# A change to a kernel

A Trainium2 kernel in raw Bass. Each change is traced through the code before it is run; then its result is given, and at the end why.

## The inputs

From the reference program:

~~~python
D_MODEL = 1024
BATCH = 1
SEQ = 1024
DEPTH = 1
CTX_LEN = 256
GRID_W = 64
N_MIXERS = 4
GROUP_WIDTH = D_MODEL // N_MIXERS
HEAD_DIM = 64
N_HEADS = GROUP_WIDTH // HEAD_DIM
CHUNK = 64
CONV_K = 3
GLA_GATE_RANK = 16
GLA_GATE_NORM = 16.0
RWKV_DECAY_RANK = 32
RWKV_A_RANK = 32
RWKV_G_RANK = 64
RWKV_GN_EPS = 64e-5
SSM_STATE = 128
SSM_GROUPS = 2
SSM_HPG = N_HEADS // SSM_GROUPS
SSM_XBC = GROUP_WIDTH + 2 * SSM_GROUPS * SSM_STATE
N_EXPERTS = 64
TOP_K = 8
EXPERT_DIM = 256
SHARED_DIM = 256
ROUTED_SCALE = 2.5
MOE_BLOCK = 128
RMS_EPS = 1e-6
IN_SPLITS = (
    GROUP_WIDTH, GROUP_WIDTH, GROUP_WIDTH, GROUP_WIDTH, GLA_GATE_RANK, GLA_GATE_RANK,
    GROUP_WIDTH, GROUP_WIDTH, GROUP_WIDTH, RWKV_DECAY_RANK, RWKV_DECAY_RANK, RWKV_A_RANK, RWKV_G_RANK,
    GROUP_WIDTH, SSM_XBC, N_HEADS, N_HEADS,
    3 * GROUP_WIDTH, GROUP_WIDTH, N_HEADS, N_HEADS, N_HEADS, N_HEADS,
)
IN_WIDTH = sum(IN_SPLITS)
kernel_name = "hymba_style_bidir_hybrid_moe_block"
~~~

The reference program's inputs, by name, type and shape:

~~~text
x: float32 [1, 1024, 1024]
c: float32 [1, 1024]
ctx: float32 [1, 256, 1024]
c_ctx: float32 [1024]
norm1_g: float32 [1, 1024]
norm2_g: float32 [1, 1024]
w_mod: float32 [1, 1024, 6144]
b_mod: float32 [1, 6144]
w_in: float32 [1, 1024, 4056]
w_out: float32 [1, 1024, 1024]
gla_gate_w2: float32 [1, 2, 16, 256]
gla_gate_b: float32 [1, 2, 256]
gla_norm_g: float32 [1, 256]
rwkv_w_w2: float32 [1, 2, 32, 256]
rwkv_w0: float32 [1, 2, 256]
rwkv_a_w2: float32 [1, 32, 256]
rwkv_a0: float32 [1, 256]
rwkv_g_w2: float32 [1, 64, 256]
rwkv_k_k: float32 [1, 256]
rwkv_k_a: float32 [1, 256]
rwkv_r_k: float32 [1, 4, 64]
rwkv_ln_g: float32 [1, 256]
rwkv_ln_b: float32 [1, 256]
ssm_conv_w: float32 [1, 3, 3, 768]
ssm_conv_b: float32 [1, 768]
ssm_A_log: float32 [1, 2, 4]
ssm_dt_bias: float32 [1, 2, 4]
ssm_D: float32 [1, 4]
ssm_norm_g: float32 [1, 256]
dn_conv_w: float32 [1, 3, 3, 768]
dn_A_log: float32 [1, 2, 4]
dn_dt_bias: float32 [1, 2, 4]
dn_norm_g: float32 [1, 256]
router_w: float32 [1, 1024, 64]
router_bias: float32 [1, 64]
exp_w_gate: float32 [1, 64, 1024, 256]
exp_w_up: float32 [1, 64, 1024, 256]
exp_w_down: float32 [1, 64, 256, 1024]
sh_w_gate: float32 [1, 1024, 256]
sh_w_up: float32 [1, 1024, 256]
sh_w_down: float32 [1, 256, 1024]
final_norm_g: float32 [1024]
~~~

## The kernel

This version passes the check below. Parts that the changes do not touch are left out, as marked.

~~~python
import concourse.bass as bass
from concourse import mybir
from contextlib import ExitStack
F32 = mybir.dt.float32
I32 = mybir.dt.int32
U32 = mybir.dt.uint32
ALU = mybir.AluOpType
ACT = mybir.ActivationFunctionType
AX = mybir.AxisListType
P = 128
D = 1024
KC = D // P
SEQ, CTX = 1024, 256
XT, CT = SEQ // P, CTX // P
NT = XT + CT
TOK = NT * P
GW = 256
NH, HD = 4, 64
GRID = 64
ROWS = SEQ // GRID
RMS_EPS = 1e-6
# ... lines 22 to 27 stand in the diff
C_Z, C_XBC, C_DT = 1984, 2240, 3008
D_QKV, D_Z, D_BA = 3016, 3784, 4040
class Carve:
    def __init__(self, arena, at):
        self.arena, self.at = arena, at
    def take(self, *shape):
        n = 1
        for s in shape:
            n *= s
        view = self.arena[:, self.at:self.at + n]
        self.at += n
        assert self.at <= self.arena.shape[1], ("SBUF is full", self.at)
        if len(shape) == 2:
            view = view.rearrange("p (a b) -> p a b", a=shape[0])
        elif len(shape) == 3:
            view = view.rearrange("p (a b c) -> p a b c", a=shape[0], b=shape[1])
        elif len(shape) == 4:
            view = view.rearrange("p (a b c d) -> p a b c d", a=shape[0], b=shape[1], c=shape[2])
        return view
def hold(eng, sem, value):
    eng.wait_ge(sem, value)
    if not isinstance(value, int):
        eng.nop(nofuse=True)
class Chain:
    def __init__(self, eng, sem):
        self.eng, self.sem, self.n, self.shift = eng, sem, 0, 0
# ... lines 54 to 77 left out
class Phase:
    def __init__(self, nc):
        self.nc, self.held = nc, []
# ... lines 81 to 91 left out
def constants(nc, k, ctx):
    made = ctx.semaphore("constants_made")
    v0 = ctx.semaphore("constants_base")
    with nc.Block() as block:
        @block.gpsimd
        def _(pool):
# ... lines 98 to 104 left out
            for buf, op, base, cm, step, fill in (
# ... lines 106 to 108 left out
                nc.gpsimd.affine_select(out=buf, in_=buf, compare_op=op, fill=fill, base=base,
                                        pattern=[[step, P]], channel_multiplier=cm).then_inc(made, 1)
# ... lines 111 to 121 left out
            TT = nc.gpsimd.tensor_tensor
# ... lines 123 to 139 left out
def modulation(nc, k, ctx, cr, c, c_ctx, w_mod, b_mod, norm1_g, norm2_g):
    sem = lambda n: ctx.semaphore(n)
    loaded, gates_b, act_in = sem("mod_vectors_loaded"), sem("mod_gate_bias_loaded"), sem("silu_ready")
# ... lines 143 to 149 left out
    W = cr.take(2, KC, D)
    PC, PG = k.ps[0], k.ps[1:3]
    wv = w_mod[0].rearrange("(p c) (s n) -> s p c n", c=KC, s=6)
    with nc.Block() as block:
        @block.sync
        def _(sp):
            sp.dma_start(cc[:, 0, :], c.rearrange("a (p c) -> p (a c)", c=KC)).then_inc(loaded, 16)
            sp.dma_start(cc[:, 1, :], c_ctx.rearrange("(p c) -> p c", c=KC)).then_inc(loaded, 16)
            sp.dma_start(bcol, b_mod.rearrange("a (s p c) -> p (a s) c", s=6, c=KC)).then_inc(loaded, 16)
            sp.dma_start(gcol[:, 0, :], norm1_g.rearrange("a (p c) -> p (a c)", c=KC)).then_inc(loaded, 16)
            sp.dma_start(gcol[:, 1, :], norm2_g.rearrange("a (p c) -> p (a c)", c=KC)).then_inc(loaded, 16)
            for n, s in enumerate((2, 5)):
                sp.dma_start(k.gate[n], b_mod[0:1, s * D:(s + 1) * D].to_broadcast([P, D])).then_inc(gates_b, 16)
            for s in range(6):
                if s >= 2:
                    sp.wait_ge(done, s - 1)
                sp.dma_start(W[:, s % 2], wv[s]).then_inc(w_in[s % 2], 16)
        @block.scalar
        def _(act):
            act.wait_ge(loaded, 80)
            nc.scalar.activation(sc, cc, ACT.Silu).then_inc(act_in, 1)
# ... lines 171 to 192 left out
        def _(dve):
            chain = Chain(dve, vch)
            dve.wait_ge(gates_b, 32)
            for n, s in enumerate((2, 5)):
                dve.wait_ge(done, s + 1)
                for half in range(2):
                    g = k.gate[n][:, half * 512:(half + 1) * 512]
                    nc.vector.tensor_tensor(g, g, PG[half][:, 0:512], ALU.add).then_inc(gateout, 1)
            dve.wait_ge(loaded, 80)
# ... lines 202 to 205 left out
            for n, (sh, scl) in enumerate(((0, 1), (3, 4))):
                for j in range(2):
# ... lines 208 to 211 left out
                    nc.vector.tensor_copy(k.add_col[n][j], modc[:, sh, :, j]).then_inc(colout, 1)
            dve.wait_ge(colout, 6)
def normed_hidden(nc, k, ctx, cr, x, ctx_in):
    sem = lambda n: ctx.semaphore(n)
    x_in = [sem("x_even_loaded"), sem("x_odd_loaded")]
    sq, xn_ready, turned, vch = sem("squares_summed"), sem("xn_ready"), sem("x_turned"), sem("norm_chain")
    out = [sem("h_written_by_act"), sem("h_written_by_dve")]
    X = cr.take(2, D)
    XN = cr.take(2, D)
# ... lines 221 to 226 left out
    with nc.Block() as block:
        @block.sync
        def _(sp):
            for t in range(NT):
                if t >= 2:
                    sp.wait_ge(xn_ready, t - 1)
                sp.dma_start(X[:, t % 2], tiles[t]).then_inc(x_in[t % 2], 16)
        @block.scalar
        def _(act):
            for t in range(NT + 1):
# ... lines 237 to 242 left out
                if t >= 1:
                    u = t - 1
                    j = 1 if u < CT else 0
                    act.wait_ge(turned, u + 1)
                    for c in range(KC // 2):
                        nc.scalar.activation(k.hT[:, c, u * P:(u + 1) * P],
                                             k.ps[4 * (u % 2) + c // 4][:, (c % 4) * P:(c % 4 + 1) * P], ACT.Identity,
                                             bias=k.add_col[0][j][:, c:c + 1],
                                             scale=k.mul_col[0][j][:, c:c + 1]).then_inc(out[0], 1)
        @block.vector
        def _(dve):
            chain = Chain(dve, vch)
            for t in range(NT + 1):
                if t < NT:
# ... lines 257 to 259 left out
                    if t >= 2:
                        dve.wait_ge(turned, t - 1)
                    nc.vector.tensor_scalar(XN[:, t % 2], X[:, t % 2], ri[:, t % 2], None,
                                            ALU.mult).then_inc(xn_ready, 1)
                if t >= 1:
                    u = t - 1
                    j = 1 if u < CT else 0
                    dve.wait_ge(turned, u + 1)
# ... lines 268 to 273 left out
        def _(pe):
            for t in range(NT):
# ... lines 276 to 282 left out
                last.then_inc(turned, 1)
def project(nc, k, ctx, cr, w_in, name, groups):
    sem = lambda n: ctx.semaphore(name + n)
# ... lines 286 to 288 left out
    W = cr.take(2, KC, 512)
# ... lines 290 to 341 left out
def gla(nc, k, ctx, cr, w_in, gate_w2, gate_b, norm_g, y_dram):
    sem = lambda n: ctx.semaphore("gla_" + n)
# ... lines 344 to 399 left out
    cr = Carve(cr.arena, top)
# ... lines 401 to 403 left out
    S, SM, UL, tmp = (cr.take(2, 2, HD) for _ in range(4))
# ... lines 405 to 409 left out
    at = lambda i, stage, d, n: i * (2 * n) + (2 * stage + d + 1)
# ... lines 411 to 417 left out
    ps = [k.ps[6 + d][:, GW:2 * GW] for d in range(2)]
    with nc.Block() as block:
# ... lines 420 to 455 left out
        def _(act):
            act.wait_ge(qt_zero, 1)
            with act.Fori(0, NT) as i:
# ... lines 459 to 462 left out
                for d in range(2):
                    hold(act, pe_s, at(i, TURN, d, NPE))
                    turned = pt[d].rearrange("p (n m) -> p n m", n=4)
# ... lines 466 to 501 left out
def head_norm_gate(nc, k, ctx, cr, name, O, G, norm_g, y_dram, m):
    sem = lambda n: ctx.semaphore(name + "_post_" + n)
    gain_in, silu, ready, written, vch = sem("gain_loaded"), sem("silu"), sem("ready"), sem("written"), sem("chain")
# ... lines 505 to 507 left out
    Y = cr.take(XT, GW)
# ... lines 509 to 532 left out
def conv_silu(nc, k, ctx, cr, name, U, C, T, conv_w, conv_b, turned):
    sem = lambda n: ctx.semaphore(name + "_conv_" + n)
    w_in, w_turned, w_out, acc, silu, tr = (sem("w_loaded"), sem("w_turned"), sem("w_ready"), sem("sum_done"),
                                            sem("silu_done"), sem("token_tile_ready"))
    out = [sem("token_tile_out_by_act"), sem("token_tile_out_by_dve")]
    vch = sem("chain")
# ... lines 539 to 541 left out
    WC = cr.take(rows)
    per = 4 if len(turned) == 4 else 3
    jobs = [(t, a) for t in range(NT) for a in range(0, len(turned), per)]
    with nc.Block() as block:
# ... lines 546 to 600 left out
        def _(act):
            for ct in range(n_ct):
                act.wait_ge(acc, ct // 2 + 1)
                bias = 0.0 if conv_b is None else WC[:, 9 * n_ct + ct:9 * n_ct + ct + 1]
                nc.scalar.activation(C[:, ct, :], C[:, ct, :], ACT.Silu, bias=bias).then_inc(silu, 1)
            leave(act, nc.scalar.copy, 0)
def decay_rates(nc, k, ctx, cr, name, raw, dt_bias, a_log, DT, A, beta_raw, BETA):
    sem = lambda n: ctx.semaphore(name + "_rate_" + n)
    par_in, v_ready, ea, ex, w_ready, ln, vch = (sem("loaded"), sem("abs_ready"), sem("exp_a_ready"),
                                                 sem("exp_ready"), sem("one_plus_ready"), sem("ln_ready"), sem("chain"))
    n = NT * 2 * NH
    bias, al = cr.take(2 * NH), cr.take(2 * NH)
# ... lines 613 to 648 left out
def mamba(nc, k, ctx, cr, w_in, conv_w, conv_b, a_log, dt_bias, d_skip, norm_g, y_dram):
    sem = lambda n: ctx.semaphore("ssm_" + n)
# ... lines 651 to 653 left out
    RAW, DT, A = (cr.take(NT, 2 * NH) for _ in range(3))
# ... lines 655 to 660 left out
    cr = Carve(cr.arena, top)
# ... lines 662 to 667 left out
    S, tmp, tmp2 = cr.take(2, GW), cr.take(2, GW), cr.take(2, GW)
# ... lines 669 to 672 left out
    at = lambda i, stage, d, n: i * (2 * n) + (2 * stage + d + 1)
# ... lines 674 to 753 left out
    cr = Carve(cr.arena, top)
    par_in, silu, ready, written, vch2 = (sem("post_loaded"), sem("post_silu"), sem("post_ready"), sem("post_written"),
                                          sem("post_chain"))
    gain, dsk = cr.take(GW), cr.take(NH)
    Y, SQ, GS = (cr.take(XT, GW) for _ in range(3))
# ... lines 759 to 788 left out
class Inverse:
    NPE, NACT, NDVE = 10, 6, 7
    LINKS = 0
    def __init__(self, nc, k, sem, cr, banks):
        self.nc, self.k, self.b = nc, k, banks
        self.D, self.DT, self.Y, self.X, self.T1, self.N = (cr.take(2, NH, P) for _ in range(6))
        self.NL = {b: cr.take(2, NH, P) for b in (32, 64, 128)}
        self.pe_s, self.act_s, self.dve_s, self.pool_s = (sem("inv_pe_stage"), sem("inv_act_stage"),
                                                         sem("inv_dve_stage"), sem("inv_pool_stage"))
    @staticmethod
    def at(i, stage, d, n):
        return i * (2 * n) + (2 * stage + d + 1)
# ... lines 801 to 808 left out
        at, prod = self.at, self.products
# ... lines 810 to 839 left out
        for after, what in ((0, ((self.D, 0),)), (1, ((self.D, 0),)), (2, ((self.D, 0),)),
                            (4, ((self.X, 0), (self.T1, 1))), (6, ((self.T1, 1),)), (8, ((self.T1, 1),))):
# ... lines 842 to 848 left out
        for after, what in ((0, ("DT",)), (1, ("DT", "Y")), (2, ("Y",)), (3, ("Y",)), (5, ("Y", "X")),
                            (7, ("Y", "X")), (9, ("Y",))):
# ... lines 851 to 866 left out
def deltanet(nc, k, ctx, cr, w_in, conv_w, a_log, dt_bias, norm_g, y_dram):
    sem = lambda n: ctx.semaphore("dn_" + n)
    T = cr.take(NT, 3 * GW)
    Z = cr.take(NT, GW)
    BA, DT, G, BETA = (cr.take(NT, 4 * NH), cr.take(NT, 2 * NH), cr.take(NT, 2 * NH), cr.take(NT, 2 * NH))
# ... lines 872 to 879 left out
    cr = Carve(cr.arena, top)
# ... lines 881 to 897 left out
    cr = Carve(cr.arena, top)
# ... lines 899 to 908 left out
    S, t2 = cr.take(2, 2, HD), cr.take(2, 2, HD)
# ... lines 910 to 914 left out
    at = lambda i, stage, d, n: i * (2 * n) + (2 * stage + d + 1)
    tile = lambda i, d: i if d == 0 else (NT + 1 - i) % NT
    hv = heads
    with nc.Block() as block:
# ... lines 919 to 969 left out
        def _(act):
            act.wait_ge(zeroed, 2)
            with act.Fori(0, NT) as i:
                for d in range(2):
                    hold(act, pe_s, at(i, TURN, d, NPE))
                    b2, b3 = heads(bank(d, 2)), heads(bank(d, 3))
# ... lines 976 to 987 left out
        def _(dve):
# ... lines 989 to 992 left out
            with dve.Fori(0, NT) as i:
# ... lines 994 to 1014 left out
                for d in range(2):
# ... lines 1016 to 1018 left out
                    STT = nc.vector.scalar_tensor_tensor
# ... lines 1020 to 1046 left out
def rwkv(nc, k, ctx, cr, low, w_in, w_w2, w0, a_w2, a0, g_w2, k_k, k_a, r_k, ln_g, ln_b, y_dram):
    sem = lambda n: ctx.semaphore("rwkv_" + n)
# ... lines 1049 to 1137 left out
    cr = Carve(cr.arena, top)
    O = cr.take(2, NT, GW)
    after = cr.at
# ... lines 1141 to 1149 left out
    S, t2 = cr.take(2, 2, HD), cr.take(2, 2, HD)
# ... lines 1151 to 1155 left out
    at = lambda i, stage, d, n: i * (2 * n) + (2 * stage + d + 1)
    tile = lambda i, d: i if d == 0 else (NT + 1 - i) % NT
    with nc.Block() as block:
# ... lines 1159 to 1237 left out
        def _(dve):
# ... lines 1239 to 1242 left out
            with dve.Fori(0, NT) as i:
                chain.enter(i, 4)
                TT, STT = nc.vector.tensor_tensor, nc.vector.scalar_tensor_tensor
# ... lines 1246 to 1284 left out
    cr = Carve(cr.arena, after)
    par_in, ready, written, pch = sem("post_loaded"), sem("post_ready"), sem("post_written"), sem("post_chain")
    lg, lb, rk = (cr.take(GW) for _ in range(3))
    Y, SQ, BO = (cr.take(XT, GW) for _ in range(3))
    ss, rs, rt = (cr.take(XT * NH) for _ in range(3))
    hv3 = lambda b: b.rearrange("p t (h d) -> p (t h) d", d=HD)
    with nc.Block() as block:
# ... lines 1292 to 1299 left out
        def _(dve):
            chain = Chain(dve, pch)
            TT = nc.vector.tensor_tensor
            R = lambda n: RKV[:, CT:, n * GW:(n + 1) * GW]
# ... lines 1304 to 1325 left out
def mixed_out(nc, k, ctx, cr, x, w_out, y_dram, xn_dram, X1, HT):
    sem = lambda n: ctx.semaphore("mix_" + n)
    w_in, y_in, x_in = sem("w_loaded"), [sem("y_even"), sem("y_odd")], [sem("x_even"), sem("x_odd")]
    yt, mm, xt = sem("y_turned"), sem("product_done"), sem("xn_turned")
    ya, yd, x1, sq, xn, ha, hd, st, vch = (sem("yT_by_act"), sem("yT_by_dve"), sem("x1_ready"), sem("squares"),
                                           sem("xn_ready"), sem("h_by_act"), sem("h_by_dve"), [sem("xn_even_stored"), sem("xn_odd_stored")],
                                           sem("chain"))
    W = cr.take(KC, D)
    Y, X, YT, XN, junk = (cr.take(2, D) for _ in range(5))
    ss, rs, ri = (cr.take(2, 1) for _ in range(3))
    rt = cr.take(1)
    ps = k.ps
    with nc.Block() as block:
        @block.sync
        def _(sp):
            for t in range(XT):
                if t >= 2:
                    sp.wait_ge(yt, t - 1)
                sp.dma_start(Y[:, t % 2], y_dram[t * P:(t + 1) * P, :]).then_inc(y_in[t % 2], 16)
                if t == 0:
                    sp.dma_start(W, w_out[0].rearrange("(p c) n -> p c n", c=KC)).then_inc(w_in, 16)
                if t >= 2:
                    sp.wait_ge(x1, t - 1)
                sp.dma_start(X[:, t % 2], x[0, t * P:(t + 1) * P, :]).then_inc(x_in[t % 2], 16)
                if t >= 1:
                    sp.wait_ge(xn, t)
                    sp.dma_start(xn_dram[(t - 1) * P:t * P, :], XN[:, (t - 1) % 2]).then_inc(st[(t - 1) % 2], 16)
            sp.wait_ge(xn, XT)
            sp.dma_start(xn_dram[(XT - 1) * P:XT * P, :], XN[:, (XT - 1) % 2]).then_inc(st[(XT - 1) % 2], 16)
# ... lines 1355 to 1357 left out
        def _(pe):
            pe.wait_ge(w_in, 16)
            for t in range(XT + 1):
                if t < XT:
# ... lines 1362 to 1366 left out
                    pe.wait_ge(ya, t + 1)
                    pe.wait_ge(yd, t + 1)
# ... lines 1369 to 1387 left out
        def _(act):
            for t in range(XT + 1):
                if t < XT:
# ... lines 1391 to 1393 left out
                    nc.scalar.copy(YT[:, t % 2, 0:512], ps[0][:, :]).then_inc(ya, 1)
                if t >= 1:
# ... lines 1396 to 1401 left out
                    for c in range(KC // 2):
                        last = nc.scalar.activation(HT[:, c, u * P:(u + 1) * P], ps[4][:, c * P:(c + 1) * P],
                                                    ACT.Identity, bias=k.add_col[1][0][:, c:c + 1],
                                                    scale=k.mul_col[1][0][:, c:c + 1])
                    last.then_inc(ha, 1)
        @block.vector
        def _(dve):
            chain = Chain(dve, vch)
            for t in range(XT + 1):
                if t < XT:
# ... lines 1412 to 1414 left out
                    nc.vector.tensor_copy(YT[:, t % 2, 512:], ps[1][:, :]).then_inc(yd, 1)
                if t >= 1:
# ... lines 1417 to 1423 left out
                    nc.vector.tensor_tensor(X1[:, u], X1[:, u], X[:, u % 2], ALU.add).then_inc(x1, 1)
# ... lines 1425 to 1427 left out
                    if u >= 2:
                        dve.wait_ge(st[u % 2], 16 * (u // 2))
# ... lines 1430 to 1437 left out
def shared_and_scores(nc, k, ctx, cr, HT, router_w, router_b, wg, wu, wd, ACC, SC, SB):
    sem = lambda n: ctx.semaphore("shared_" + n)
    r_in, b_in, gu_in, d_in = sem("router_loaded"), sem("bias_loaded"), sem("gate_up_loaded"), sem("down_loaded")
    lg, sc, up, sil, hid, dn, vch = (sem("logits_ready"), sem("scores_ready"), sem("up_done"), sem("silu_done"),
                                     sem("hidden_ready"), sem("down_done"), sem("chain"))
    out = [sem("out_by_act"), sem("out_by_dve")]
    RW, RB = cr.take(KC, NE), cr.take(NE)
    WG, WU, WD = cr.take(KC, ED), cr.take(KC, ED), cr.take(2, D)
    HID = cr.take(2, SEQ)
    SG = cr.take(2, 512)
    kc = lambda w: w.rearrange("(p c) n -> p c n", c=KC)
    with nc.Block() as block:
        @block.sync
        def _(sp):
            sp.dma_start(RW, kc(router_w[0])).then_inc(r_in, 16)
            sp.dma_start(RB, router_b[0:1, :].to_broadcast([P, NE])).then_inc(b_in, 16)
            sp.dma_start(WG, kc(wg[0])).then_inc(gu_in, 16)
            sp.dma_start(WU, kc(wu[0])).then_inc(gu_in, 16)
            sp.dma_start(WD, wd[0].rearrange("(p c) n -> p c n", c=2)).then_inc(d_in, 16)
        @block.tensor
        def _(pe):
# ... lines 1459 to 1464 left out
            pe.wait_ge(gu_in, 32)
            for n in range(4):
                f, a = n // 2, (n % 2) * 512
                if n >= 2:
                    pe.wait_ge(hid, n - 1)
# ... lines 1470 to 1473 left out
                last.then_inc(up, 1)
            pe.wait_ge(d_in, 16)
            pe.wait_ge(hid, 4)
            for n in range(2 * XT):
                t, half = n // 2, n % 2
                if n >= 4:
                    pe.wait_ge(out[n % 2], (n - 4) // 2 + 1)
                for f in range(2):
                    last = nc.tensor.matmul(k.ps[1 + n % 4][:, :], HID[:, f, t * P:(t + 1) * P],
                                            WD[:, f, half * 512:(half + 1) * 512], start=(f == 0), stop=(f == 1))
                last.then_inc(dn, 1)
        @block.scalar
        def _(act):
            act.wait_ge(lg, 1)
            nc.scalar.activation(SC, k.ps[0][:, :].rearrange("p (t e) -> p t e", e=NE), ACT.Sigmoid).then_inc(sc, 1)
            for n in range(4):
                act.wait_ge(up, n + 1)
                if n >= 2:
                    act.wait_ge(hid, n - 1)
                nc.scalar.activation(SG[:, n % 2], k.ps[1 + 2 * (n % 2)][:, :], ACT.Silu).then_inc(sil, 1)
            for n in range(0, 2 * XT, 2):
                act.wait_ge(dn, n + 1)
                nc.scalar.copy(ACC[:, n // 2, 0:512], k.ps[1 + n % 4][:, :]).then_inc(out[0], 1)
        @block.vector
        def _(dve):
            chain = Chain(dve, vch)
            dve.wait_ge(sc, 1)
            dve.wait_ge(b_in, 16)
            chain(nc.vector.tensor_tensor(SB, SC, each(RB, XT), ALU.add))
            for n in range(4):
                f, a = n // 2, (n % 2) * 512
                dve.wait_ge(sil, n + 1)
                nc.vector.tensor_tensor(HID[:, f, a:a + 512], SG[:, n % 2], k.ps[2 + 2 * (n % 2)][:, :],
                                        ALU.mult).then_inc(hid, 1)
# ... lines 1508 to 1514 stand in the diff
        sem("rows_ready"), sem("block_ends_counted"), sem("block_experts_turned"), sem("buffer_zeroed"),
        sem("ids_scattered"), sem("ids_loaded"), sem("ids_as_float"), sem("ids_turned"))
    M, W, RK, DS, R, SEL = (cr.take(XT, NE) for _ in range(6))
    RNK = cr.take(XT, NE)
    TOT = cr.take(XT, NE)
    T8 = cr.take(XT, 8)
    OFF, CNT, NB, END, ST, c1 = (cr.take(NE) for _ in range(6))
    ONE = cr.take(NE)
    den = cr.take(XT)
# ... lines 1524 to 1530 stand in the diff
    flat = lambda b: b.rearrange("p t e -> p (t e)")
    with nc.Block() as block:
        @block.gpsimd
        def _(pool):
            nc.gpsimd.memset(Z, 0).then_inc(zero, 1)
            nc.gpsimd.iota(TK, [[P, XT]], base=0, channel_multiplier=1).then_inc(tok, 1)
            nc.gpsimd.iota(BI, [[0, 1]], base=0, channel_multiplier=1).then_inc(tok, 1)
# ... lines 1538 to 1540 left out
            for t in range(XT):
                for s in range(TOPK):
                    nc.gpsimd.indirect_dma_start(
                        out=buf_dram, out_offset=bass.IndirectOffsetOnAxis(ap=DST[:, t, s:s + 1], axis=0),
                        in_=TK[:, t:t + 1], in_offset=None).then_inc(scat, 16)
            pool.wait_ge(scat, 16 * XT * TOPK)
        @block.sync
        def _(sp):
            sp.wait_ge(zero, 1)
            sp.dma_start(buf_dram.rearrange("(a b) o -> a (b o)", a=P), Z).then_inc(zeroed, 16)
            sp.wait_ge(scat, 16 * XT * TOPK)
            sp.dma_start(IL, buf_dram.rearrange("(a b) o -> a (b o)", a=P)).then_inc(idx_in, 16)
        @block.tensor
        def _(pe):
            pe.wait_ge(m_ready, 1)
# ... lines 1556 to 1562 stand in the diff
        def _(dve):
            chain = Chain(dve, vch)
            TT, TS, STT = nc.vector.tensor_tensor, nc.vector.tensor_scalar, nc.vector.scalar_tensor_tensor
            chain(nc.vector.memset(ONE, 1.0))
            for t in range(XT):
                last = nc.vector.max(T8[:, t], SB[:, t])
            chain(last)
            for t in range(XT):
                last = nc.vector.match_replace(RK[:, t], T8[:, t], SB[:, t], -BIG)
            chain(last)
            TT(M, RK, SB, ALU.not_equal).then_inc(m_ready, 1)
            dve.wait_ge(m_ready, 1)
            chain(TT(W, SC, M, ALU.mult))
            chain(nc.vector.tensor_reduce(den, W, AX.X, ALU.add))
            chain(nc.vector.reciprocal(den, den))
            chain(TS(den, den, 2.5, None, ALU.mult))
            chain(TT(W, W, over(den, NE), ALU.mult))
            for t in range(XT):
                last = nc.vector.tensor_tensor_scan(R[:, t], ONE, M[:, t], 0.0, ALU.mult, ALU.add)
            chain(last)
            chain(TT(R, R, M, ALU.mult))
            dve.wait_ge(cum, 1)
            nc.vector.tensor_copy(flat(RNK), k.ps[0][:, :])
            chain(nc.vector.tensor_copy(flat(TOT), k.ps[1][:, :]))
            chain(nc.vector.tensor_copy(OFF, TOT[:, 0]))
# ... lines 1588 to 1594 stand in the diff
            chain(TT(ST, END, NB, ALU.subtract))
            chain(TS(ST, ST, float(P), None, ALU.mult))
            chain(TT(DS, RNK, each(ST, XT), ALU.add))
            for s in range(TOPK):
                chain(STT(SEL, R, float(s + 1), DS, ALU.is_equal, ALU.mult))
                chain(nc.vector.tensor_reduce(DF[:, :, s], SEL, AX.X, ALU.add))
                chain(STT(SEL, R, float(s + 1), W, ALU.is_equal, ALU.mult))
                chain(nc.vector.tensor_reduce(WK[:, :, s], SEL, AX.X, ALU.add))
            nc.vector.tensor_copy(DST, DF).then_inc(dst, 1)
# ... lines 1604 to 1744 stand in the diff
    g_in, used, gain_in, vch, sq, ready, st = ([sem(f"rows_{n}") for n in range(NB)], sem("rows_used"), sem("gain"),
                                               sem("chain"), sem("squares"), sem("ready"), [sem("even_stored"), sem("odd_stored")])
    G, FG, junk = cr.take(NB, D), cr.take(D), cr.take(2, D)
    OUT = cr.take(2, D)
    ss, rs, ri = (cr.take(2, 1) for _ in range(3))
    rt = cr.take(1)
    with nc.Block() as block:
        @block.gpsimd
        def _(pool):
            for n in range(XT * TOPK):
                t, s = n // TOPK, n % TOPK
                if n >= NB:
                    pool.wait_ge(used, n - NB + 1)
                nc.gpsimd.indirect_dma_start(
                    out=G[:, n % NB], out_offset=None, in_=y_dram,
                    in_offset=bass.IndirectOffsetOnAxis(ap=DST[:, t, s:s + 1], axis=0)).then_inc(g_in[n % NB], 16)
        @block.sync
        def _(sp):
            sp.dma_start(FG, final_g.rearrange("(a n) -> a n", a=1).to_broadcast([P, D])).then_inc(gain_in, 16)
            for t in range(XT):
                sp.wait_ge(ready, t + 1)
                sp.dma_start(out[0, t * P:(t + 1) * P, :], OUT[:, t % 2]).then_inc(st[t % 2], 16)
            for s in st:
# ... lines 1768 to 1774 left out
        def _(dve):
            chain = Chain(dve, vch)
            dve.wait_ge(gain_in, 16)
            for t in range(XT):
                for s in range(TOPK):
                    n = t * TOPK + s
                    dve.wait_ge(g_in[n % NB], 16 * (n // NB + 1))
# ... lines 1782 to 1791 left out
                if t >= 2:
                    dve.wait_ge(st[t % 2], 16 * (t // 2))
                nc.vector.scalar_tensor_tensor(OUT[:, t % 2], X1[:, t], ri[:, t % 2], FG, ALU.mult,
                                               ALU.mult).then_inc(ready, 1)
def block_kernel(nc, io, out):
    ctx = ExitStack()
    with ctx:
        k = Kernel()
        arena = ctx.enter_context(nc.sbuf_tensor("arena", [P, 52800], F32))
        k.ps = [ctx.enter_context(nc.psum_tensor(f"bank{n}", [P, 512], F32)) for n in range(8)]
        k.ps = [b[:, :] for b in k.ps]
        y_dram = nc.dram_tensor("mixed", (SEQ, D), F32, kind="Internal").ap()
        cr = Carve(arena, 0)
        k.ident, k.ones, k.ge, k.gt, k.le, k.lt = (cr.take(P) for _ in range(6))
# ... lines 1806 to 1810 left out
        k.mul_col = [[cr.take(KC) for _ in range(2)] for _ in range(2)]
        k.add_col = [[cr.take(KC) for _ in range(2)] for _ in range(2)]
# ... lines 1813 to 1815 left out
        at = lambda a: Carve(arena, a)
        with Phase(nc) as c:
            constants(nc, k, c)
        with Phase(nc) as c:
            modulation(nc, k, c, at(keep), io["c"], io["c_ctx"], io["w_mod"], io["b_mod"], io["norm1_g"], io["norm2_g"])
        with Phase(nc) as c:
            normed_hidden(nc, k, c, at(free), io["x"], io["ctx"])
        with Phase(nc) as c:
            gla(nc, k, c, at(free), io["w_in"], io["gla_gate_w2"], io["gla_gate_b"], io["gla_norm_g"], y_dram)
        with Phase(nc) as c:
            mamba(nc, k, c, at(free), io["w_in"], io["ssm_conv_w"], io["ssm_conv_b"], io["ssm_A_log"],
                  io["ssm_dt_bias"], io["ssm_D"], io["ssm_norm_g"], y_dram)
        with Phase(nc) as c:
            deltanet(nc, k, c, at(free), io["w_in"], io["dn_conv_w"], io["dn_A_log"], io["dn_dt_bias"],
                     io["dn_norm_g"], y_dram)
        with Phase(nc) as c:
            rwkv(nc, k, c, at(free), keep, io["w_in"], io["rwkv_w_w2"], io["rwkv_w0"], io["rwkv_a_w2"], io["rwkv_a0"],
                 io["rwkv_g_w2"], io["rwkv_k_k"], io["rwkv_k_a"], io["rwkv_r_k"], io["rwkv_ln_g"], io["rwkv_ln_b"],
                 y_dram)
        X1 = at(keep).take(XT, D)
        ACC = at(keep + XT * D).take(XT, D)
# ... lines 1837 to 1857 stand in the diff
        'gla_gate_w2', 'gla_gate_b', 'gla_norm_g', 'rwkv_w_w2', 'rwkv_w0', 'rwkv_a_w2', 'rwkv_a0', 'rwkv_g_w2',
        'rwkv_k_k', 'rwkv_k_a', 'rwkv_r_k', 'rwkv_ln_g', 'rwkv_ln_b', 'ssm_conv_w', 'ssm_conv_b', 'ssm_A_log',
        'ssm_dt_bias', 'ssm_D', 'ssm_norm_g', 'dn_conv_w', 'dn_A_log', 'dn_dt_bias', 'dn_norm_g', 'router_w',
        'router_bias', 'exp_w_gate', 'exp_w_up', 'exp_w_down', 'sh_w_gate', 'sh_w_up', 'sh_w_down', 'final_norm_g']
def kernel(**inputs):
    import numpy as _np
# ... lines 1864 to 1868 left out
    for name in _INS:
        a = _np.ascontiguousarray(inputs[name])
        arrays[f"in_{name}_dram"] = a
        args[name] = nc.dram_tensor(f"in_{name}_dram", a.shape, _mybir.dt.from_np(a.dtype), kind="ExternalInput").ap()
    out = nc.dram_tensor("out_0_dram", (1, SEQ, D), _mybir.dt.float32, kind="ExternalOutput").ap()
# ... lines 1874 to 1876 left out
~~~

## The check

Each version is built for the chip and then run in the instruction-level simulator with its race detector on. The run must end, and the outputs must be finite and agree with the reference within bounds. A version can fail by a data race, a semaphore race, a deadlock, NaN or inf, wrong values, a read of memory that it has not written, or a refusal by the build. The simulator fills memory that was never written with NaN and refuses most reads of bytes that still belong to an earlier tile. The race detector takes semaphore waits and drains, with what follows from them, as order. Queue order serves between TensorE's matmuls and transposes, except in the row-tile case below; on another engine it does not order a compute instruction's write after an earlier compute instruction's read, whatever the distance. It also counts as data races, when nothing orders them, two engines on one PSUM bank and 32-partition quadrant, reads included; two matmuls from different row tiles of one tiling mode into one bank and quadrant; and two Pool instructions in which different Q7 cores both read or both write the same 16 partitions, the cores being counted from each operand's start partition. A wait on an engine's compute instruction covers its earlier compute instructions. Most reads of SBUF or PSUM bytes last written under another tensor's name are refused, padding included.

## Change 1, to the kernel above

~~~diff
--- before.py
+++ after.py
@@ -22,6 +22,7 @@
 GN_EPS = 64e-5
 NE, TOPK, ED = 64, 8, 256
 NBLK = 128
+RING = 3
 BIG = 1e30
 A_Q, A_G, A_GL = 0, 768, 1024
 B_R, B_WL, B_GL = 1056, 1824, 1920
@@ -1508,7 +1509,7 @@
             for n in range(1, 2 * XT, 2):
                 dve.wait_ge(dn, n + 1)
                 nc.vector.tensor_copy(ACC[:, n // 2, 512:], k.ps[1 + n % 4][:, :]).then_inc(out[1], 1)
-def dispatch(nc, k, ctx, cr, SC, SB, buf_dram, DST, WK, BEX, IDX):
+def dispatch(nc, k, ctx, cr, SC, SB, buf_dram, DST, WK, TAB, LAST, IDX):
     sem = lambda n: ctx.semaphore("disp_" + n)
     vch, m_ready, cum, zero, tok, dst, bex_t, bex_r, zeroed, scat, idx_in, idx_f, idx_t = (
         sem("chain"), sem("mask_ready"), sem("ranks_ready"), sem("zeros_made"), sem("token_ids_made"),
@@ -1524,7 +1525,8 @@
     DF = cr.take(XT, 8)
     blk = cr.take(1)
     nb_le = cr.take(NE)
-    bx = cr.take(1)
+    bx = cr.take(2)
+    step = cr.take(NE)
     Z, TK = cr.take(P).bitcast(I32), cr.take(XT).bitcast(I32)
     IL, IF = cr.take(P).bitcast(I32), cr.take(P)
     BI = cr.take(1).bitcast(I32)
@@ -1556,7 +1558,8 @@
             nc.tensor.matmul(k.ps[0][:, :], k.gt, flat(M), start=True, stop=True)
             nc.tensor.matmul(k.ps[1][:, :], k.ones, flat(M), start=True, stop=True).then_inc(cum, 1)
             pe.wait_ge(bex_t, 1)
-            nc.tensor.transpose(k.ps[2][0:1, 0:P], bx, k.ident).then_inc(bex_r, 1)
+            nc.tensor.transpose(k.ps[2][0:1, 0:P], bx[:, 0:1], k.ident)
+            nc.tensor.transpose(k.ps[2][0:1, P:2 * P], bx[:, 1:2], k.ident).then_inc(bex_r, 1)
             pe.wait_ge(idx_f, 1)
             nc.tensor.transpose(k.ps[3][:, 0:P], IF, k.ident).then_inc(idx_t, 1)
         @block.vector
@@ -1588,7 +1591,7 @@
             for t in range(1, XT):
                 chain(TT(RNK[:, t], RNK[:, t], OFF, ALU.add))
                 chain(TT(OFF, OFF, TOT[:, t], ALU.add))
-            chain(TS(NB, OFF, 0.0, None, ALU.is_gt))
+            chain(nc.vector.memset(NB, 1.0))
             for b in range(1, SEQ // P):
                 chain(STT(NB, OFF, float(b * P), NB, ALU.is_gt, ALU.add))
             chain(nc.vector.tensor_tensor_scan(END, ONE, NB, 0.0, ALU.mult, ALU.add))
@@ -1604,141 +1607,203 @@
             dve.wait_ge(tok, 2)
             chain(nc.vector.tensor_copy(blk, BI))
             chain(TS(nb_le, END, blk, None, ALU.is_le))
-            chain(nc.vector.tensor_reduce(bx, nb_le, AX.X, ALU.add))
-            TS(bx, bx, float(NE - 1), None, ALU.min).then_inc(bex_t, 1)
+            chain(nc.vector.tensor_reduce(bx[:, 1:2], nb_le[:, 0:NE - 1], AX.X, ALU.add))
+            chain(TS(bx[:, 1:2], bx[:, 1:2], 1.0, None, ALU.add))
+            chain(nc.vector.memset(step, 1.0))
+            chain(nc.vector.memset(step[:, RING - 1::RING], 1.0 - RING))
+            chain(TT(nb_le, nb_le, step, ALU.mult))
+            nc.vector.tensor_reduce(bx[:, 0:1], nb_le[:, 0:NE - 1], AX.X, ALU.add).then_inc(bex_t, 1)
+            nc.vector.tensor_copy(LAST[0:1, :], END[0:1, :])
             dve.wait_ge(bex_r, 1)
-            chain(nc.vector.tensor_copy(BEX[0:1, :], k.ps[2][0:1, 0:P]))
+            chain(nc.vector.tensor_copy(TAB[0:1, :], k.ps[2][0:1, 0:2 * P]))
             dve.wait_ge(idx_in, 16)
             nc.vector.tensor_copy(IF, IL).then_inc(idx_f, 1)
             dve.wait_ge(idx_t, 1)
             chain(nc.vector.tensor_copy(IDX[:, 0:NBLK], k.ps[3][:, 0:P]))
-def experts(nc, k, ctx, cr, wg, wu, wd, xn_dram, y_dram, BEX, IDX):
+class Turn:
+    def __init__(self, t, off):
+        self.n = t * 2 + off if off else t * 2
+        self.half = t + off // 2 if off // 2 else t
+        self.q = off % 2
+    @classmethod
+    def at(cls, n):
+        return cls(0, n)
+def experts(nc, k, ctx, cr, wg, wu, wd, xn_dram, y_dram, TAB, END, IDX):
     sem = lambda n: ctx.semaphore("exp_" + n)
     two = lambda n: [sem(n + "_even"), sem(n + "_odd")]
-    gu_free, d_free, gu_in, d_in = two("gate_up_free"), two("down_free"), two("gate_up_loaded"), two("down_loaded")
-    idx, g_in, turned, xa, xd = (two("index_ready"), two("rows_gathered"), two("rows_turned"), two("xT_by_act"),
-                                 two("xT_by_dve"))
-    up, sil, hid, ht, hto, dn, ya, yd, st = (two("up_done"), two("silu_done"), two("hidden_ready"),
-                                             two("hidden_turned"), two("hiddenT_ready"), two("down_done"),
-                                             two("y_by_act"), two("y_by_dve"), two("y_stored"))
-    WGU, WD = cr.take(2, KC, 2 * ED), cr.take(2, 2, D)
+    loaded = [sem(f"slot{r}_loaded") for r in range(RING)]
+    arrived, idx, g_in, st = sem("experts_arrived"), sem("index_ready"), two("rows_gathered"), two("y_stored")
+    turned, xa, xd, up, sil = (sem("rows_turned"), sem("xT_by_act"), sem("xT_by_dve"), sem("up_done"),
+                               sem("silu_done"))
+    hid, ht, hto, dn, ya, yd = (sem("hidden_ready"), sem("hidden_turned"), sem("hiddenT_ready"), sem("down_done"),
+                                sem("y_by_act"), sem("y_by_dve"))
+    WGU, WD = cr.take(RING, 2, KC, ED), cr.take(RING, 2, D)
     G, XTT, YB = cr.take(2, D), cr.take(2, KC, P), cr.take(2, D)
     SG, H, HT = cr.take(2, ED), cr.take(2, ED), cr.take(2, 2, P)
     ID = cr.take(2, 1).bitcast(I32)
     ps = k.ps
-    PAIRS = NBLK // 2
+    LAST = NBLK - 2
+    TRIPS = LAST // 2
     with nc.Block() as block:
         @block.sync
         def _(sp):
-            for q in range(2):
-                sp.sem_inc(gu_free[q], 1)
-                sp.sem_inc(d_free[q], 1)
-                sp.sem_inc(st[q], 16)
-            with sp.Fori(0, PAIRS) as i:
-                e = [sp.value_load(BEX[0:1, bass.ds(i * 2 + q, 1)], min_val=0, max_val=NE - 1) for q in range(2)]
-                for q in range(2):
-                    hold(sp, gu_free[q], i + 1)
-                    for n, w in enumerate((wg, wu)):
-                        sp.dma_start(WGU[:, q, :, n * ED:(n + 1) * ED],
-                                     w[0, bass.ds(e[q], 1)].rearrange("e (p c) n -> p (e c) n", c=KC)).then_inc(
-                                         gu_in[q], 16)
-                for q in range(2):
-                    hold(sp, d_free[q], i + 1)
-                    sp.dma_start(WD[:, q], wd[0, bass.ds(e[q], 1)].rearrange("e (p c) n -> p (e c) n",
-                                                                             c=2)).then_inc(d_in[q], 16)
+            def gate_up(e, r):
+                for n, w in enumerate((wg, wu)):
+                    sp.dma_start(WGU[:, r, n], w[0, e].rearrange("e (p c) n -> p (e c) n", c=KC)).then_inc(
+                        loaded[r], 16)
+            def down(e, r):
+                sp.dma_start(WD[:, r], wd[0, e].rearrange("e (p c) n -> p (e c) n", c=2)).then_inc(loaded[r], 16)
+            def follow(e, r, i):
+                end = sp.value_load(END[0:1, bass.ds(i * RING + r, 1)], min_val=1, max_val=NBLK)
+                hold(sp, up, end)
+                gate_up(e, r)
+                hold(sp, loaded[(r - 1) % RING], i * 48 + (96 if r else 48))
+                sp.sem_inc(arrived, 1)
+                hold(sp, dn, end)
+                down(e, r)
+            sp.sem_inc(st[0], 16)
+            sp.sem_inc(st[1], 16)
+            for r in range(RING):
+                gate_up(bass.ds(r, 1), r)
+                down(bass.ds(r, 1), r)
+            for r in range(RING - 1):
+                sp.wait_ge(loaded[r], 48)
+                sp.sem_inc(arrived, 1)
+            with sp.Fori(0, (NE - RING) // RING) as i:
+                for r in range(RING):
+                    follow(bass.ds(i * RING + (RING + r), 1), r, i)
+            for e in range(NE // RING * RING, NE):
+                follow(bass.ds(e, 1), e % RING, e // RING - 1)
+            sp.wait_ge(loaded[(NE - 1) % RING], 48 * (1 + (NE - 1) // RING))
+            sp.sem_inc(arrived, 1)
         @block.gpsimd
         def _(pool):
-            with pool.Fori(0, PAIRS) as i:
-                for q in range(2):
-                    hold(pool, idx[q], i + 1)
-                    nc.gpsimd.indirect_dma_start(
-                        out=G[:, q], out_offset=None, in_=xn_dram,
-                        in_offset=bass.IndirectOffsetOnAxis(ap=ID[:, q], axis=0)).then_inc(g_in[q], 16)
+            def gather(b):
+                hold(pool, idx, b.n + 1)
+                nc.gpsimd.indirect_dma_start(
+                    out=G[:, b.q], out_offset=None, in_=xn_dram,
+                    in_offset=bass.IndirectOffsetOnAxis(ap=ID[:, b.q], axis=0)).then_inc(g_in[b.q], 16)
+            with pool.Fori(0, TRIPS + 1) as t:
+                for off in range(2):
+                    gather(Turn(t, off))
         @block.tensor
         def _(pe):
-            with pe.Fori(0, PAIRS) as i:
-                for q in range(2):
-                    hold(pe, g_in[q], i * 16 + 16)
-                    if q == 1:
-                        for s in (xa, xd):
-                            hold(pe, s[0], i + 1)
-                    for c in range(KC):
-                        last = nc.tensor.transpose(ps[c // 4][:, (c % 4) * P:(c % 4 + 1) * P], G[:, q, c::KC], k.ident)
-                    last.then_inc(turned[q], 1)
-                    hold(pe, xa[q], i + 1)
-                    hold(pe, xd[q], i + 1)
-                    hold(pe, gu_in[q], i * 32 + 32)
-                    for c in range(KC):
-                        last = nc.tensor.matmul(ps[2 + q][:, :], XTT[:, q, c], WGU[:, q, c],
-                                                start=(c == 0), stop=(c == KC - 1))
-                    last.then_inc(up[q], 1)
-                for q in range(2):
-                    hold(pe, hid[q], i + 1)
-                    pe.sem_inc(gu_free[q], 1)
-                    if q == 1:
-                        hold(pe, hto[0], i + 1)
+            def turn(b):
+                hold(pe, g_in[b.q], b.half * 16 + 16)
+                for c in range(KC):
+                    last = nc.tensor.transpose(ps[c // 4][:, (c % 4) * P:(c % 4 + 1) * P], G[:, b.q, c::KC], k.ident)
+                last.then_inc(turned, 1)
+            def hidden(b, slot, need):
+                hold(pe, arrived, need)
+                hold(pe, xa, b.n + 1)
+                hold(pe, xd, b.n + 1)
+                W = WGU[:, slot, :, :, :].rearrange("p a g c n -> p (a g) c n")
+                for c in range(KC):
+                    last = nc.tensor.matmul(ps[2 + b.q][:, :].rearrange("p (g n) -> p g n", g=2), XTT[:, b.q, c],
+                                            W[:, :, c], start=(c == 0), stop=(c == KC - 1))
+                last.then_inc(up, 1)
+            def fold(b):
+                hold(pe, hid, b.n + 1)
+                for f in range(2):
+                    last = nc.tensor.transpose(ps[4][:, f * P:(f + 1) * P], H[:, b.q, f::2], k.ident)
+                last.then_inc(ht, 1)
+            def widen(b, slot):
+                hold(pe, hto, b.n + 1)
+                hold(pe, ya, b.n + 1)
+                hold(pe, yd, b.n + 1)
+                W = WD[:, slot, :, :].rearrange("p a f n -> p (a f) n")
+                for half in range(2):
                     for f in range(2):
-                        last = nc.tensor.transpose(ps[4][:, f * P:(f + 1) * P], H[:, q, f::2], k.ident)
-                    last.then_inc(ht[q], 1)
-                    hold(pe, hto[q], i + 1)
-                    hold(pe, d_in[q], i * 16 + 16)
-                    if q == 1:
-                        for s in (ya, yd):
-                            hold(pe, s[0], i + 1)
-                    for half in range(2):
-                        for f in range(2):
-                            last = nc.tensor.matmul(ps[6 + half][:, :], HT[:, q, f],
-                                                    WD[:, q, f, half * 512:(half + 1) * 512],
-                                                    start=(f == 0), stop=(f == 1))
-                    last.then_inc(dn[q], 1)
-                for q in range(2):
-                    hold(pe, ya[q], i + 1)
-                    hold(pe, yd[q], i + 1)
-                    pe.sem_inc(d_free[q], 1)
+                        last = nc.tensor.matmul(ps[6 + half][:, :], HT[:, b.q, f],
+                                                W[:, f, half * 512:(half + 1) * 512], start=(f == 0), stop=(f == 1))
+                last.then_inc(dn, 1)
+            def where(b):
+                s = pe.value_load(TAB[0:1, bass.ds(b.n, 1)], min_val=0, max_val=RING - 1)
+                return bass.ds(s, 1)
+            def count(b):
+                return pe.value_load(TAB[0:1, bass.ds(b.n + NBLK, 1)], min_val=1, max_val=NE)
+            pe.sem_inc(ya, 1)
+            pe.sem_inc(yd, 1)
+            turn(Turn.at(0))
+            hidden(Turn.at(0), bass.ds(0, 1), 1)
+            turn(Turn.at(1))
+            fold(Turn.at(0))
+            with pe.Fori(0, TRIPS) as t:
+                for off in range(2):
+                    b0, b1, b2 = (Turn(t, off + d) for d in range(3))
+                    hidden(b1, where(b1), count(b1))
+                    turn(b2)
+                    widen(b0, where(b0))
+                    fold(b1)
+            widen(Turn.at(LAST), where(Turn.at(LAST)))
         @block.scalar
         def _(act):
-            with act.Fori(0, PAIRS) as i:
-                for q in range(2):
-                    hold(act, turned[q], i + 1)
-                    for c in range(KC // 2):
-                        last = nc.scalar.activation(XTT[:, q, c], ps[0][:, c * P:(c + 1) * P], ACT.Identity,
-                                                    bias=k.add_col[1][0][:, c:c + 1],
-                                                    scale=k.mul_col[1][0][:, c:c + 1])
-                    last.then_inc(xa[q], 1)
-                for q in range(2):
-                    hold(act, up[q], i + 1)
-                    nc.scalar.activation(SG[:, q], ps[2 + q][:, 0:ED], ACT.Silu).then_inc(sil[q], 1)
-                for q in range(2):
-                    hold(act, ht[q], i + 1)
-                    nc.scalar.copy(HT[:, q], ps[4][:, 0:2 * P].rearrange("p (f n) -> p f n", f=2)).then_inc(hto[q], 1)
-                    hold(act, dn[q], i + 1)
-                    hold(act, st[q], i * 16 + 16)
-                    nc.scalar.copy(YB[:, q, 0:512], ps[6][:, :]).then_inc(ya[q], 1)
-                    hold(act, ya[q], i + 1)
-                    hold(act, yd[q], i + 1)
-                    act.dma_start(y_dram[bass.ds((i * 2 + q) * P, P), :], YB[:, q]).then_inc(st[q], 16)
-            for q in range(2):
-                act.wait_ge(st[q], 16 * PAIRS + 16)
+            def flat_half(b):
+                hold(act, turned, b.n + 1)
+                for c in range(KC // 2):
+                    last = nc.scalar.activation(XTT[:, b.q, c], ps[0][:, c * P:(c + 1) * P], ACT.Identity,
+                                                bias=k.add_col[1][0][:, c:c + 1], scale=k.mul_col[1][0][:, c:c + 1])
+                last.then_inc(xa, 1)
+            def silu(b):
+                hold(act, up, b.n + 1)
+                nc.scalar.activation(SG[:, b.q], ps[2 + b.q][:, 0:ED], ACT.Silu).then_inc(sil, 1)
+            def store(b):
+                hold(act, dn, b.n + 1)
+                hold(act, st[b.q], b.half * 16 + 16)
+                nc.scalar.copy(YB[:, b.q, 0:512], ps[6][:, :]).then_inc(ya, 1)
+                hold(act, ya, b.n + 2)
+                hold(act, yd, b.n + 2)
+                act.dma_start(y_dram[bass.ds(b.n * P, P), :], YB[:, b.q]).then_inc(st[b.q], 16)
+            def fold(b):
+                hold(act, ht, b.n + 1)
+                nc.scalar.copy(HT[:, b.q], ps[4][:, 0:2 * P].rearrange("p (f n) -> p f n", f=2)).then_inc(hto, 1)
+            flat_half(Turn.at(0))
+            silu(Turn.at(0))
+            flat_half(Turn.at(1))
+            fold(Turn.at(0))
+            with act.Fori(0, TRIPS) as t:
+                for off in range(2):
+                    b0, b1, b2 = (Turn(t, off + d) for d in range(3))
+                    silu(b1)
+                    flat_half(b2)
+                    store(b0)
+                    fold(b1)
+            store(Turn.at(LAST))
+            act.wait_ge(st[0], 16 * (TRIPS + 2))
+            act.wait_ge(st[1], 16 * (TRIPS + 1))
         @block.vector
         def _(dve):
-            for q in range(2):
-                nc.vector.tensor_copy(ID[:, q], IDX[:, q:q + 1]).then_inc(idx[q], 1)
-            with dve.Fori(0, PAIRS) as i:
-                for q in range(2):
-                    hold(dve, turned[q], i + 1)
-                    nc.vector.tensor_copy(ID[:, q], IDX[:, bass.ds(i * 2 + 2 + q, 1)]).then_inc(idx[q], 1)
-                    for c in range(KC // 2, KC):
-                        last = nc.vector.tensor_scalar(XTT[:, q, c], ps[1][:, (c - 4) * P:(c - 3) * P],
-                                                       k.mul_col[1][0][:, c:c + 1], k.add_col[1][0][:, c:c + 1],
-                                                       ALU.mult, ALU.add)
-                    last.then_inc(xd[q], 1)
-                for q in range(2):
-                    hold(dve, sil[q], i + 1)
-                    nc.vector.tensor_tensor(H[:, q], SG[:, q], ps[2 + q][:, ED:], ALU.mult).then_inc(hid[q], 1)
-                for q in range(2):
-                    hold(dve, dn[q], i + 1)
-                    hold(dve, st[q], i * 16 + 16)
-                    nc.vector.tensor_copy(YB[:, q, 512:], ps[7][:, :]).then_inc(yd[q], 1)
+            def flat_half(b):
+                hold(dve, turned, b.n + 1)
+                for c in range(KC // 2, KC):
+                    last = nc.vector.tensor_scalar(XTT[:, b.q, c], ps[1][:, (c - 4) * P:(c - 3) * P],
+                                                   k.mul_col[1][0][:, c:c + 1], k.add_col[1][0][:, c:c + 1],
+                                                   ALU.mult, ALU.add)
+                last.then_inc(xd, 1)
+            def index(b):
+                nc.vector.tensor_copy(ID[:, b.q], IDX[:, bass.ds(b.n, 1)]).then_inc(idx, 1)
+            def gated(b):
+                hold(dve, sil, b.n + 1)
+                nc.vector.tensor_tensor(H[:, b.q], SG[:, b.q], ps[2 + b.q][:, ED:], ALU.mult).then_inc(hid, 1)
+            def store(b):
+                hold(dve, dn, b.n + 1)
+                hold(dve, st[b.q], b.half * 16 + 16)
+                nc.vector.tensor_copy(YB[:, b.q, 512:], ps[7][:, :]).then_inc(yd, 1)
+            index(Turn.at(0))
+            index(Turn.at(1))
+            flat_half(Turn.at(0))
+            index(Turn.at(2))
+            gated(Turn.at(0))
+            flat_half(Turn.at(1))
+            index(Turn.at(3))
+            with dve.Fori(0, TRIPS) as t:
+                for off in range(2):
+                    b0, b1, b2, b4 = (Turn(t, off + d) for d in (0, 1, 2, 4))
+                    gated(b1)
+                    flat_half(b2)
+                    index(b4)
+                    store(b0)
+            store(Turn.at(LAST))
 def combine(nc, k, ctx, cr, X1, ACC, DST, WK, y_dram, final_g, out):
     sem = lambda n: ctx.semaphore("fin_" + n)
     NB = 4
@@ -1837,21 +1902,22 @@
         small = Carve(arena, keep + 2 * XT * D)
         SC, SB = small.take(XT, NE), small.take(XT, NE)
         DST, WK = small.take(XT, TOPK).bitcast(I32), small.take(XT, TOPK)
-        BEX, IDX = small.take(NBLK).bitcast(I32), small.take(NBLK + 2).bitcast(I32)
+        TAB, IDX = small.take(2 * NBLK).bitcast(I32), small.take(NBLK + 2).bitcast(I32)
+        LAST = small.take(NE).bitcast(I32)
         rest = small.at
         HT = small.take(KC, SEQ)
         xn_dram = nc.dram_tensor("normed_rows", (SEQ, D), F32, kind="Internal").ap()
         buf_dram = nc.dram_tensor("grouped_tokens", (NBLK * P, 1), I32, kind="Internal").ap()
-        yb_dram = nc.dram_tensor("expert_rows", (NBLK * P, D), F32, kind="Internal").ap()
+        yb_dram = nc.dram_tensor("expert_rows", ((NBLK - 1) * P, D), F32, kind="Internal").ap()
         with Phase(nc) as c:
             mixed_out(nc, k, c, at(small.at), io["x"], io["w_out"], y_dram, xn_dram, X1, HT)
         with Phase(nc) as c:
             shared_and_scores(nc, k, c, at(small.at), HT, io["router_w"], io["router_bias"], io["sh_w_gate"],
                               io["sh_w_up"], io["sh_w_down"], ACC, SC, SB)
         with Phase(nc) as c:
-            dispatch(nc, k, c, at(rest), SC, SB, buf_dram, DST, WK, BEX, IDX)
+            dispatch(nc, k, c, at(rest), SC, SB, buf_dram, DST, WK, TAB, LAST, IDX)
         with Phase(nc) as c:
-            experts(nc, k, c, at(rest), io["exp_w_gate"], io["exp_w_up"], io["exp_w_down"], xn_dram, yb_dram, BEX, IDX)
+            experts(nc, k, c, at(rest), io["exp_w_gate"], io["exp_w_up"], io["exp_w_down"], xn_dram, yb_dram, TAB, LAST, IDX)
         with Phase(nc) as c:
             combine(nc, k, c, at(rest), X1, ACC, DST, WK, yb_dram, io["final_norm_g"], out)
 _INS = ['x', 'c', 'ctx', 'c_ctx', 'norm1_g', 'norm2_g', 'w_mod', 'b_mod', 'w_in', 'w_out',
~~~

### Trace

**Step 1. Hunks in order.**
- `RING = 3` is new.
- `dispatch` takes `TAB, LAST` in place of `BEX`. `bx` grows to two columns and `step` (64 floats) is new.
- Two transposes into bank 2, columns 0:128 and 128:256, replace one.
- `NB` starts at 1.0 everywhere, so an empty expert gets a block.
- The table tail computes a slot column and a count column, copies `END` to `LAST` and copies 256 values to `TAB`.
- `experts` is rewritten: a three-slot weight ring loaded once per expert, single semaphores in place of most pairs, 127 blocks in place of 128, and the PE stages skewed.
- `small` gains 128+64 words, and `yb_dram` shrinks to 127·128 rows.

**Step 2. Are 127 blocks enough?** The assignments sum to 1024·8 = 8192. Block count is the sum of max(1, ceil(c/128)). With n non-empty experts it is at most 64 + (8192−n)/128, and n ≥ 8, so at most 64+63 = 127. Each c ≤ 1024, and thresholds b = 1..7 give up to 8 blocks. `DST` therefore stays below 127·128 and `yb_dram` holds every row. The last store, `Turn.at(LAST)` = 126, ends exactly at row 16256.

**Step 3. The table.** For block j, `nb_le[:, 0:NE - 1]` counts the finished experts among 0..62, which is the expert index E, capped at 63. Column 1 is E+1. `step` is 1 except −2 at 2, 5, ..., 62. Since `END` is non-decreasing, the weighted prefix is E mod 3: E=2 gives 2, E=3 gives 0, E=63 gives 0. Each DVE write is chained before its reader, and `nb_le` is overwritten only after the chained first reduce. The last reduce increments `bex_t`, which covers column 1 too. The second transpose clears has_written bits only, by the Trainium skill's PSUM page, and leaves columns 0:128 intact. Bank 2 is read after `bex_r`.

**Step 4. `LAST[0:1, :]` has no increment of its own.** Its source `END` was chained, and the following chained `TAB` copy on the same engine covers it. Readers are in the next phase. Both buffers lie below `rest`, so neither dispatch nor expert scratch overlaps them.

**Step 5. Space and shapes.** `experts` needs 12288+6144+6144+1536+2 = 26114 words. With `small` at 1602 it ends at keep+44100. `mixed_out` ends at about keep+44616, up only 192 words. The start of `keep` is partly unseen, but the growth is 768 bytes per partition. `take` supports four dims. `WGU[:, slot, :, :, :]` is [P,1,2,8,256], rearranged to [P,2,8,256]; `W[:, :, c]` is [P,2,256] against a [P,2,256] bank view, 512 fp32 columns, one bank.

**Step 6. Weight ring counts.** Initial loads put 48 on each slot. `arrived` becomes 2 for experts 0 and 1. Trip i=0, r=0, expert 3: wait `up` ≥ END[0], load gate/up, wait `loaded[2]` ≥ 48, `arrived` 3. For r=1, expert 4: `loaded[0]` ≥ 96, which is expert 3 complete. Middle trip i=10, r=2, expert 35: `loaded[1]` ≥ 576, twelve loads (1, 4, ..., 34), correct. The loop has 61//3 = 20 trips, up to expert 62. Expert 63 uses i=20: `loaded[2]` ≥ 1008 = 21·48, correct. The final wait is 48·22 = 1056 on slot 0, 22 loads, and `arrived` reaches 64. Could a later load on one slot help meet an earlier threshold? Expert e−3 is fully awaited in `follow(e-2)`, before expert e is issued, so no.

**Step 7. Ring overwrite and deadlock.** Gate/up of expert e waits `up` ≥ END[e−3], so every `hidden` of the old expert is complete. The down weights wait on `dn` likewise. For progress, `dn` = END[e−3] needs `hidden` of the next block, of expert e−2, which needs `arrived` ≥ e−1. `follow(e)` has already raised it to e. `up` ≥ END[e−3] needs only `arrived` ≥ e−2. Two empty experts in a row would break this chain, but `memset(NB, 1.0)` gives each one a block. No cycle is present.

**Step 8. PE, banks 0 and 1.** The order is turn0, hidden0, turn1, fold0, then hidden(b1), turn(b2), widen(b0), fold(b1). turn(b2) overwrites banks 0/1; hidden(b1) has already waited `xa` and `xd` ≥ b1+1. `XTT[q]` for b2 is rewritten after `turned` ≥ b2+1, and that transpose follows hidden(b0) in the PE's completion order, which the skill's TensorE page gives for matmuls.

**Step 9. Banks 2 to 4, H, SG, HT.** hidden(b1) overwrites the bank of b1−2, whose `gated` was awaited by fold(b1−2). `gated` waits `sil`, so ACT and DVE do not meet in that bank. `H[q]` is rewritten after silu(b1), after hidden(b1), after fold(b1−2). Bank 4 is rewritten by fold(b1) after widen(b0) waited `hto` ≥ b0+1. `HT[q]` is rewritten after `ht` of fold(b1), issued behind widen(b1−2).

**Step 10. Banks 6/7 and stores.** PE adds 1 to `ya` and `yd`. widen(0) needs 1, widen(b) needs b+1, meaning store b−1 is copied out. Can ACT's increment replace PE's initial one? It follows `dn`, which follows that increment. ACT waits `ya`, `yd` ≥ n+2 before the DMA. `st` for block 2 is half 1, 32: initial 16 plus store 0. Finals: even, 64 stores plus one = 65 = 63+2; odd, 63+1 = 64. Both match.

**Step 11. Gathers.** `index(b4)` rewrites `ID[q]` after `turned` ≥ b2+1, so gather b2 has landed and read it. Gather b overwrites `G[q]` after `idx` ≥ b+1, which follows turn(b−2). The last turn is 127: half 63, `g_in[1]` 1024 = 64·16, and the pool issues 64 trips. Each gather is awaited before the next on its semaphore, so counts do not mix.

**Step 12. Edge read.** At t=62, `index` reads IDX columns 128 and 129, while the printed copy fills 0:128. Might these be unwritten? They sit inside 130 columns, and their indices are never gathered, because the pool stops at 127. The region moved by 128 words to about keep+17920. Deltanet's and the other phases' large buffers probably wrote it earlier in the same arena, but its `free` base is left out, so this stays a small risk.

**Step 13. Registers.** PE now does six `value_load`s per loop body, and the SP loop three. The bounds hold: slot 0..2, count 1..64, end 1..127; the TAB index reaches 126+128 = 254 < 256. The Trainium skill does not say how many registers an engine has.

**Step 14. Weighing.** No fault was found. The riskiest new access is PE's register-selected read of `WGU`/`WD` against SP reloading that slot. It is closed by `hold(pe, arrived, need)` one way, and by `hold(sp, up, end)` and `hold(sp, dn, end)` the other. The residue is register pressure and the two IDX edge columns. The forecast is a pass.

Verdict before the run: it passes the check (chance of passing: 84 in 100).

### Result

The version passed the check. It also gave the right result on a Trainium2 chip.

## Why change 1 passed

A near version failed with a data race:

~~~text
RaceCondition: Single-core race (core 0)
READ(arena) without proper synchronization with prior op WRITE(arena) that updates exp_slot0_loaded to 64, but this READ only waited on exp_slot0_loaded >= 48 since its last clear or decrement (450 increments before that are not counted). The prior op is SDMA packets on HWDGE queue of SP (qSPDynamicHW) engines 0,1,2,3,4,5,6,7,8,9,10,11,12,13,14,15 (#109 on engine 0).
[cut]
~~~

From that version to this one:

~~~diff
--- before.py
+++ after.py
@@ -1658,5 +1658,5 @@
                 hold(sp, up, end)
                 gate_up(e, r)
-                hold(sp, loaded[(r - 1) % RING], (i + 1 if r else i) * 48 + (48 if r == 0 else 0))
+                hold(sp, loaded[(r - 1) % RING], i * 48 + (96 if r else 48))
                 sp.sem_inc(arrived, 1)
                 hold(sp, dn, end)
@@ -1909,5 +1909,5 @@
         xn_dram = nc.dram_tensor("normed_rows", (SEQ, D), F32, kind="Internal").ap()
         buf_dram = nc.dram_tensor("grouped_tokens", (NBLK * P, 1), I32, kind="Internal").ap()
-        yb_dram = nc.dram_tensor("expert_rows", (NBLK * P, D), F32, kind="Internal").ap()
+        yb_dram = nc.dram_tensor("expert_rows", ((NBLK - 1) * P, D), F32, kind="Internal").ap()
         with Phase(nc) as c:
             mixed_out(nc, k, c, at(small.at), io["x"], io["w_out"], y_dram, xn_dram, X1, HT)
~~~

A slot of the weight ring is reloaded while PE is still walking through blocks. PE knows a load only through `hold(pe, arrived, need)`, so each `sp.sem_inc(arrived, 1)` must follow a wait for the whole expert it stands for: three DMAs, 48 on `loaded[r]`.

In `follow` the increment vouches for the previous expert. At i=0, r=0 that is expert 2, and `loaded[2]` ≥ 48 is enough. At i=0, r=1 it is expert 3, the second load of slot 0, so `i * 48 + (96 if r else 48)` gives 96.

The near version's expression gives 48 there. Expert 0's first load had already met that, so `arrived` could announce expert 3 while its DMAs were in flight. The message fits: the write takes `exp_slot0_loaded` to 64, which is 48 plus the first gate/up DMA, and the read is covered only to 48. It does not print the reader; likely it is PE's matmul on `WGU`. The other differing line, the size of `yb_dram`, is not in this message.

The rule comes from the DMA skill page: only a DMA's full increment shows that its data landed. The reverse direction is held by `hold(sp, up, end)` and `hold(sp, dn, end)`. `memset(NB, 1.0)` gives every expert a block, so those waits can be met in ring order.

The trace in hindsight. Step 6 decided it: its case r=1, `loaded[0]` ≥ 96 for expert 3, is exactly where the near version waited for 48. Its other counts recount correctly: 576 = 12·48, 1008 = 21·48, 1056 = 22·48. Step 7 closes the reload and the progress of the ring.

Step 12 guessed that earlier phases "probably wrote" the two edge columns of `IDX`; the writers and the `free` base are left out. Step 5 rested on the unseen start of `keep`, and step 13 left the number of registers open. The passing run settles all three for the simulator and the build, and the chip run gave right values. No run shows which phase wrote those columns.

To carry over. When a ring of weight slots announces arrivals through a separate counter, work out for each slot, the first wrapped one above all, which load the announcing wait covers, and check that its threshold includes all of that load's DMA increments.
